# A change to a kernel

A Trainium2 kernel in raw Bass. Each change is traced through the code before it is run; then its result is given, and at the end why.

## The inputs

From the reference program:

~~~python
D_MODEL = 1024
BATCH = 1
SEQ = 512
DEPTH = 1
D_FF = 2816
FOX_HEADS = 8
FOX_HEAD_DIM = 64
FOX_WIDTH = FOX_HEADS * FOX_HEAD_DIM
Q_BLOCK = 128
GLA_HEADS = 4
GLA_DK = 64
GLA_DV = 128
GLA_KEY_WIDTH = GLA_HEADS * GLA_DK
GLA_VAL_WIDTH = GLA_HEADS * GLA_DV
GLA_GATE_RANK = 16
GLA_TAU = 16.0
GLA_CHUNK = 64
NORM_EPS = 1e-6
IN_SPLITS = [FOX_WIDTH, FOX_WIDTH, FOX_WIDTH, FOX_HEADS,
             GLA_KEY_WIDTH, GLA_KEY_WIDTH, GLA_VAL_WIDTH, GLA_GATE_RANK, GLA_VAL_WIDTH,
             D_MODEL, D_MODEL]
D_IN = sum(IN_SPLITS)
IN_OFFSETS = [sum(IN_SPLITS[:i + 1]) for i in range(len(IN_SPLITS) - 1)]
kernel_name = "hybrid_fox_gla_gated_macaron"
_drawn_inputs = setup_inputs
def setup_inputs(seed: int = 0) -> dict:
    key = jax.random.key(seed)
    ks = jax.random.split(key, 24)
    L = DEPTH
    def w(k, shape, fan_in):
        return jax.random.normal(k, shape, jnp.float32) * fan_in ** -0.5
    def gain(k, n):
        return 1.0 + 0.05 * jax.random.normal(k, (L, n), jnp.float32)
    return {
        "x": jax.random.normal(ks[0], (BATCH, SEQ, D_MODEL), jnp.float32),
        "ffn1_pre_g": gain(ks[1], D_MODEL),
        "ffn1_w_gate": w(ks[2], (L, D_MODEL, D_FF), D_MODEL),
        "ffn1_w_up": w(ks[3], (L, D_MODEL, D_FF), D_MODEL),
        "ffn1_w_down": w(ks[4], (L, D_FF, D_MODEL), D_FF),
        "ffn1_post_g": gain(ks[5], D_MODEL),
        "mix_pre_g": gain(ks[6], D_MODEL),
        "w_in": w(ks[7], (L, D_MODEL, D_IN), D_MODEL),
        "b_forget": 0.1 * jax.random.normal(ks[8], (L, FOX_HEADS), jnp.float32),
        "w_alpha_up": w(ks[9], (L, GLA_GATE_RANK, GLA_KEY_WIDTH), GLA_GATE_RANK),
        "b_alpha": 0.1 * jax.random.normal(ks[10], (L, GLA_KEY_WIDTH), jnp.float32),
        "gla_norm_g": gain(ks[11], GLA_VAL_WIDTH),
        "w_branch_fox": w(ks[12], (L, FOX_WIDTH, D_MODEL), FOX_WIDTH),
        "w_branch_gla": w(ks[13], (L, GLA_VAL_WIDTH, D_MODEL), GLA_VAL_WIDTH),
        "w_out": w(ks[14], (L, D_MODEL, D_MODEL), D_MODEL),
        "mix_post_g": gain(ks[15], D_MODEL),
        "ffn2_pre_g": gain(ks[16], D_MODEL),
        "ffn2_w_gate": w(ks[17], (L, D_MODEL, D_FF), D_MODEL),
        "ffn2_w_up": w(ks[18], (L, D_MODEL, D_FF), D_MODEL),
        "ffn2_w_down": w(ks[19], (L, D_FF, D_MODEL), D_FF),
        "ffn2_post_g": gain(ks[20], D_MODEL),
    }
def setup_inputs(seed=0):
    import zlib
    import numpy as np
    out = dict(_drawn_inputs(seed))
    spreads = {}
    factors = {'ffn2_post_g': 3.743}
    for name, (base, spread) in spreads.items():
        noise = np.random.default_rng([zlib.crc32(name.encode()), seed]).standard_normal(out[name].shape)
        drawn = base * np.exp(spread * noise) if base else spread * noise
        out[name] = __import__('jax').numpy.asarray(drawn.astype(out[name].dtype))
    for name, factor in factors.items():
        out[name] = (out[name] * factor).astype(out[name].dtype)
    return out
~~~

## The kernel

This version passes the check below. Parts that the changes do not touch are left out, as marked.

~~~python
from contextlib import ExitStack
import concourse.bass as bass
from concourse import mybir
F32 = mybir.dt.float32
F32R = mybir.dt.float32r
ACT = mybir.ActivationFunctionType
ALU = mybir.AluOpType
AX = mybir.AxisListType
P = 128
N = 512
D = 1024
FF = 2816
KD, KF, TT = D // P, FF // P, N // P
HALF = D // 2
UNIT = 1024
SLOTS = 4
EPS = 1e-6
FOX_H, FOX_D = 8, 64
GLA_H, GLA_DK, GLA_DV, CHUNK = 4, 64, 128, 64
# ... lines 20 to 25 left out
CLASSIC = 2
WARM = 8
QP = KF // 2 - CLASSIC
STEPS = 7
BLOCK_TILES = 8
BLOCK_UNITS = 2 * STEPS
DOWN_UNITS = BLOCK_UNITS + KF - BLOCK_TILES
FFN_UNITS = 4 * CLASSIC + STEPS * QP + DOWN_UNITS
# ... lines 34 to 38 left out
FIRST = (("k", 0), ("q", 0), ("k", 1))
FILLERS = (("q", 1), ("gq", 0), ("gq", 1), ("gk", 0), ("gk", 1), ("k", 2), ("q", 2), ("k", 3), ("q", 3),
           ("gr", 0), ("gr", 1), ("gr", 2), ("gr", 3))
FV_BANKS, GV_BANKS = (4, 5, 6, 7), (0, 1, 2, 3)
B_Z, B_S, B_PT, B_OT, B_FILL, B_GLA = 0, (4, 5), (7, 3), 0, 6, (1, 2)
U_STR = (U_FFN1 + 4 * CLASSIC, U_FFN2 + 4 * CLASSIC)
U_DOWN = (U_STR[0] + STEPS * QP, U_STR[1] + STEPS * QP)
U_END = U_DOWN[1] + DOWN_UNITS
# ... lines 47 to 53 stand in the diff
MASKED = -1e30
T_GV, T_GQ, T_GK, T_KST = 12, 16, 18, 20
T_OG = (T_GK, T_GQ, T_GK + 1, T_GQ + 1)
T_GR = (0, 1, 2, 3)
QS, KH, KL = (0, 1), (2, 4), (3, 5)
def slot(u):
    return u % SLOTS
def arrivals(u):
    return 16 * (u // SLOTS + 1 if u < U_MIX else CLASSIC + (u - U_MIX) // SLOTS + 1)
A_FFN1, A_OUT, A_FFN2 = 0, DOWN_UNITS, DOWN_UNITS + KD
A_FFN = (A_FFN1, A_FFN2)
TILES = 2
PAIRS = 2
def macaron_layer(nc, h_store, x_t, g1cols, x, w1g, w1u, w1d, g1post, gmpre, w_in, b_forget, w_alpha, b_alpha,
                  gla_g, w_bf, w_bg, w_out, gmpost, g2pre, w2g, w2u, w2d, g2post, out):
    with ExitStack() as ctx:
        def sb(name, shape, dt=F32):
            return ctx.enter_context(nc.sbuf_tensor(name, shape, dt))
        def sem(name):
            return ctx.enter_context(nc.semaphore(name))
        raw = sb("raw", [P, SLOTS, UNIT])
        w_hi = sb("w_hi", [P, SLOTS, UNIT], F32R)
        w_lo = sb("w_lo", [P, SLOTS, UNIT], F32R)
# ... lines 77 to 85 left out
        with ExitStack() as later:
            u_place = later.enter_context(nc.sbuf_tensor("u_place", [P, 2, KD, N], F32))
        u_hi = sb("u_hi", [P, KD, N], F32R)
        u_lo = sb("u_lo", [P, KD, N], F32R)
        with ExitStack() as later:
            qk = later.enter_context(nc.sbuf_tensor("qk", [P, 2, 6, N], F32R))
            later.enter_context(nc.sbuf_tensor("qk_rest", [P, T_KST - 12, N], F32))
# ... lines 93 to 98 left out
        scr = sb("scr", [P, 7 * 1024])
# ... lines 100 to 158 left out
        bank = ctx.enter_context(nc.psum_tensor("bank", [P, 8, HALF], F32))
        raw_in = [sem(f"raw_in{i}") for i in range(SLOTS)]
# ... lines 161 to 170 left out
        hi_ready, lo_ready, unit_used = sem("hi_ready"), sem("lo_ready"), sem("unit_used")
        a_hi_ready, a_lo_ready = sem("a_hi_ready"), sem("a_lo_ready")
        silu_ready, hidden_ready = sem("silu_ready"), sem("hidden_ready")
# ... lines 174 to 200 left out
        ms_out, og_ready = sem("ms_out"), sem("og_ready")
        gr_e, gr_ready = sem("gr_e"), sem("gr_ready")
        og_raw, og_hi_ready = sem("og_raw"), sem("og_hi_ready")
        og_lo_ready, merged = sem("og_lo_ready"), sem("merged")
        gate_sig, gate_mul = sem("gate_sig"), sem("gate_mul")
        out_done = sem("out_done")
        y_half, half_ms, half_ve, half_scaled, h_half = (
# ... lines 208 to 214 stand in the diff
            sem("w_sum"), sem("snap_done"), sem("quad_ready"), sem("quad_silu"), sem("quad_hidden"))
        steps = [(hh, qb) for hh in range(FOX_H) for qb in range(TT)]
        NS = len(steps)
        gla_steps = [("kst", 0), ("kst", 1)]
        for j in range(2):
            gla_steps += [("attn", 2 * j), ("attn", 2 * j + 1), ("kv", 2 * j), ("kv", 2 * j + 1),
                          ("o", 2 * j), ("ms", 2 * j), ("o", 2 * j + 1), ("ms", 2 * j + 1)]
        cum = scr[:, 2048:2560]
# ... lines 223 to 226 left out
        def pt_block(part, s):
            hh, qb = steps[s]
            first, step = (qb + 1, TT + 1) if hh % 2 == 0 else ((TT + 1) * (TT - 1 - qb), TT + 2)
            return pt[:, part, first:first + step * qb + 1:step, :]
        def pt_row(part, hh, kb):
            first = (TT + 1) * kb + kb + 1 if hh % 2 == 0 else (TT + 1) * (TT - 1 - kb)
            return pt[:, part, first:first + TT - kb, :].rearrange("p b c -> p (b c)")
# ... lines 234 to 273 left out
        def w_block(layer, q, f, kh):
            return region(layer, q)[:, :, kh * KD // 2:(kh + 1) * KD // 2, f * P:(f + 1) * P]
# ... lines 276 to 278 left out
        def w_slot(w, u):
            return w[:, slot(u), :].rearrange("p (m k c) -> p m k c", m=2, k=KD // 2)
        SUMS = {"S3": 1, "S1": 2, "S2": 3, "S4": 4}
        def summed(layer, q, name):
            return w_sum, 4 * (layer * (QP + 2) + q) + SUMS[name]
        def block_sums(layer):
            return 4 * (layer * (QP + 2) + QP)
        def parts(layer, q):
            return 3 * (layer * (QP + 1) + q)
        def pair_arrived(layer, q):
            return pair_in[q % 2], 32 * (layer * ((QP + 1 - q % 2) // 2) + q // 2 + 1)
        def str_unit(layer, q, n):
            return U_STR[layer] + STEPS * q + n
        def y_pair(q):
            return bank[:, BY[q % 2][0]:BY[q % 2][1] + 1, 0:TOK]
        w_pair, x_pair = bank[:, BW[0]:BW[1] + 1, 0:TOK], bank[:, BX[0]:BX[1] + 1, 0:TOK]
        def classic_bank(layer, j):
            return (0, 1, 2, 3, 0, 1, 2, 3)[j] if layer else (0, 1, 2, 3, 6, 7, 2, 3)[j]
# ... lines 297 to 317 stand in the diff
            return ACT_PLACES[n][:, 2 * half:2 * half + 2, :]
# ... lines 319 to 325 stand in the diff
        @block.sync
        def _(sp):
            def free(u, i=0):
                sp.wait_ge(lo_ready, i + (u - SLOTS + 1))
            def load(u, src, dst=None, i=0):
                free(u, i)
                dst = raw[:, slot(u), :] if dst is None else dst
                sp.dma_start(dst, src).then_inc(raw_in[slot(u)], 16)
            def tiles(u):
                return raw[:, slot(u), :].rearrange("p (k c) -> p k c", k=KD)
            def first_load(j):
                f = j // 2 * P
                sp.dma_start(tiles(j), kmajor((w1g, w1u)[j % 2], slice(f, f + P))).then_inc(raw_in[slot(j)], 16)
            def ffn_loads(layer, u0, wg, wu, wd, peel):
                for j in range(peel, 4 * CLASSIC):
                    f = j // 2 * P
                    load(u0 + j, kmajor((wg, wu)[j % 2], slice(f, f + P)), tiles(u0 + j))
                if layer:
                    sp.wait_ge(normed_ready, 2 * TT)
                    sp.dma_start(h_store, h[:, :, :]).then_inc(h_kept, 16)
                for q in range(QP):
                    if q == 0:
                        sp.wait_ge(*((lo_ready, U_STR[1]) if layer else (pre_ms, TT)))
                    elif q == 1:
                        sp.wait_ge(*((h_kept, 32) if layer else (lo_ready, U_STR[0])))
                    else:
                        sp.wait_ge(lo_ready, str_unit(layer, q - 2, STEPS))
# ... lines 353 to 375 stand in the diff
                        sp.dma_start(h[:, :, :], x.rearrange("(t p) d -> p t d", p=P)).then_inc(h_back, 16)
                    sp.dma_start(raw_down(layer, n), wd[n * P:(n + 1) * P, :]).then_inc(down_arrived(layer, n)[0], 16)
            def first_part(j, k0, k1, done):
                src = kmajor((w1g, w1u)[j], slice(0, P))
                sp.dma_start(tiles(j)[:, k0:k1, :], src[:, k0:k1, :]).then_inc(done, 16)
            first_part(0, 0, 2, w0_in[0])
            first_part(1, 0, 2, w0_in[1])
# ... lines 383 to 386 left out
            for t in range(TT):
                sp.dma_start(h[:, t, :], x[t * P:(t + 1) * P, :]).then_inc(x_in[t], 16)
            ffn_loads(0, U_FFN1, w1g, w1u, w1d, SLOTS)
            free(U_SMALL)
            st = raw[:, slot(U_SMALL), 0:KD * SMALL].rearrange("p (k c) -> p k c", k=KD)
            sp.dma_start(st[:, :, 0:FOX_H], kmajor(w_in, slice(C_FL, C_FL + FOX_H))).then_inc(raw_in[slot(U_SMALL)], 16)
            sp.dma_start(st[:, :, ALR:ALR + RANK], kmajor(w_in, slice(C_AL, C_AL + RANK))).then_inc(second_in[0], 16)
            for u in range(U_MIX + 1, U_GATE):
                if u == U_MIX + 8:
                    sp.wait_ge(normed_ready, TT)
                    sp.dma_start(h_store, h[:, :, :]).then_inc(h_kept, 16)
                if u == U_MIX + 4:
                    sp.wait_ge(y_scaled, TT)
                    sp.dma_start(w_al[ALR:ALR + RANK, :], w_alpha).then_inc(w_al_in, 16)
                if u in plain:
                    load(u, kmajor(w_in, slice(plain[u], plain[u] + P)), tiles(u))
                else:
                    first, col = (U_FV, C_FV) if u < U_GV else (U_GV, C_GV)
# ... lines 405 to 407 left out
            with sp.Fori(0, KD // 4) as i:
                for m in range(4):
# ... lines 410 to 415 left out
                    sp.dma_start(tiles(u + 2)[:, 0:4, :], kmajor(w_bf, bass.ds(col, P))).then_inc(raw_in[slot(u + 2)], 16)
                    sp.dma_start(tiles(u + 2)[:, 4:8, :], kmajor(w_bg, bass.ds(col, P))).then_inc(second_in[m % 2], 16)
            sp.wait_ge(h_kept, 16)
            sp.wait_ge(pv_done, FOX_H)
            sp.dma_start(h[:, :, :], h_store).then_inc(h_back, 16)
            for k in range(KD):
                if k == 2:
                    free(U_OUT + k)
                    for c, arrived in ((0, raw_in[slot(U_OUT + k)]), (HALF, second_in[0])):
                        sp.dma_start(raw[:, slot(U_OUT + k), c:c + HALF],
                                     w_out[k * P:(k + 1) * P, c:c + HALF]).then_inc(arrived, 16)
# ... lines 427 to 429 left out
            for t in range(TT - 1):
                sp.wait_ge(h_new, 8 + t + 1)
                sp.dma_start(out[t * P:(t + 1) * P, :], h[:, t, :]).then_inc(out_done, 16)
            for c in range(2):
                cols = slice(c * HALF, (c + 1) * HALF)
# ... lines 435 to 438 left out
        def _(act):
# ... lines 440 to 483 left out
            def boundary(b, u_next, small_next=False):
                r, q, half = TT * (b - 1), TT * b, b != 2
# ... lines 486 to 499 left out
                post_sq(r + 2, 2, half)
# ... lines 501 to 504 left out
                post_sq(r + 3, 3, half)
# ... lines 506 to 510 left out
            def pair_hi(layer, q, n):
                u = str_unit(layer, q, n)
                act.wait_ge(*pair_arrived(layer, q))
                if n in (1, 2, 4, 6):
                    act.wait_ge(*summed(layer, q, {1: "S3", 2: "S2", 4: "S1", 6: "S4"}[n]))
                act.wait_ge(unit_used, u - SLOTS + 1)
                nc.scalar.activation(w_slot(w_hi, u), w_source(layer, q, n), ACT.Copy).then_inc(hi_ready, 1)
            def block_hi(layer, d):
                u, (n, half) = U_DOWN[layer] + d, divmod(d, 2)
# ... lines 520 to 526 stand in the diff
                    act.wait_ge(act_sum, 4 * layer + ACT_SUM[n])
                else:
# ... lines 529 to 536 stand in the diff
                    last = nc.scalar.activation(block_snaps(n)[tt], bank[:, (DY, DW, DY)[n][tt], :], ACT.Copy)
                last.then_inc(snap_done, 1)
            def down_hi(layer, d):
                if d < BLOCK_UNITS:
                    return block_hi(layer, d)
                n, u = d - BLOCK_UNITS + BLOCK_TILES, U_DOWN[layer] + d
                act.wait_ge(*down_arrived(layer, n))
                act.wait_ge(unit_used, u - SLOTS + 1)
                nc.scalar.activation(w_hi[:, slot(u), :], raw_down(layer, n), ACT.Copy).then_inc(hi_ready, 1)
                act.wait_ge(quad_hidden, 3 * (layer * QP + n // 2 - CLASSIC) + 3)
                split_a(u, arena[:, n, :])
            def snapshot(layer, q, n, src):
                done = 3 * (layer * QP + q)
                act.wait_ge(unit_used, str_unit(layer, q, n + 1))
                if done:
                    act.wait_ge(quad_ready, parts(layer, q) - 3 + n + 1)
                nc.scalar.activation(snaps[:, n, :, :], src, ACT.Copy).then_inc(snap_done, 1)
            def silu_quads(layer, q, n):
                done = 3 * (layer * QP + q)
                tile = (both[:, 0, 0, 0:TOK], both[:, 0, 1, :], both[:, 0, 0, TOK:N])[n]
                src = tile
                if layer == 0:
                    act.wait_ge(quad_scaled, done + n + 1)
                elif n < 2:
                    act.wait_ge(quad_ready, parts(layer, q) + (1, 3)[n])
                else:
                    src = bank[:, BY[q % 2][0], 0:TOK]
                    act.wait_ge(unit_used, str_unit(layer, q, STEPS))
                    act.wait_ge(quad_hidden, done)
# ... lines 566 to 651 left out
            def heads_rounded(kind, p, src):
                for e in range(2):
                    rows = slice(FOX_D * e, FOX_D * e + FOX_D)
# ... lines 655 to 659 left out
            def second_queries(p):
                act.wait_ge(q_hi, 2 * p + 2)
                act.wait_ge(queries_padded, 2 * p + 2)
                for e in range(2):
                    rows = slice(FOX_D * e, FOX_D * e + FOX_D)
                    act.dma_start(second_query(p, e)[rows].bitcast(F32),
                                  heads_of(p, QS[e])[rows].bitcast(F32)).then_inc(q_spread[p], 16)
            def spread_keys(p):
                act.wait_ge(k_hi, 2 * p + 2)
                for e in range(2):
                    rows, other = slice(FOX_D * e, FOX_D * e + FOX_D), slice(FOX_D * (1 - e), FOX_D * (1 - e) + FOX_D)
# ... lines 671 to 718 left out
            for sl in range(SLOTS_B):
# ... lines 720 to 767 left out
                for g in gla_slots.get(sl, ()):
# ... lines 769 to 773 left out
                    if kind == "attn":
# ... lines 775 to 779 left out
                        for c in range(2):
                            rows = slice(c * CHUNK, (c + 1) * CHUNK)
# ... lines 782 to 839 left out
        def _(dve):
# ... lines 841 to 858 left out
            def uT_rest(q, t):
                dve.wait_ge(uT_hi, q - TT + 1)
                cols = slice(t * P, (t + 1) * P)
# ... lines 862 to 870 left out
            def add(r, t):
# ... lines 872 to 877 left out
            def boundary(b, u_next):
                r, q = TT * (b - 1), TT * b
                if b == 3:
# ... lines 881 to 884 left out
                    for c in range(2):
                        cols = slice(c * HALF, (c + 1) * HALF)
                        dve.wait_ge(half_ms, c + 1)
                        V.tensor_tensor(scaled[:, cols], bank[:, 6 + c, :], g_post[:, cols], ALU.mult).then_inc(half_scaled, 1)
                    dve.wait_ge(post_rstd, r + TT)
                    dve.wait_ge(half_scaled, 2)
                    for c in range(2):
                        cols = slice(c * HALF, (c + 1) * HALF)
                        V.scalar_tensor_tensor(h[:, TT - 1, cols], scaled[:, cols], rstd_post[:, r + TT - 1:r + TT],
                                               h[:, TT - 1, cols], ALU.mult, ALU.add).then_inc(h_half, 1)
# ... lines 895 to 915 left out
            def pair_sum_of(layer, q, name):
                a11, a12, a21, a22 = [w_block(layer, q, f, kh) for f in range(2) for kh in range(2)]
                out, x, y, op = {"S3": (s3_sum, a11, a21, ALU.subtract), "S1": (a21, a21, a22, ALU.add),
                                 "S2": (a11, a21, a11, ALU.subtract), "S4": (a12, a12, a11, ALU.subtract)}[name]
                if name == "S3":
                    dve.wait_ge(*pair_arrived(layer, q))
                    if q:
                        dve.wait_ge(lo_ready, str_unit(layer, q - 1, 2))
                elif name == "S1":
                    dve.wait_ge(*summed(layer, q, "S3"))
                elif name == "S2":
                    dve.wait_ge(*summed(layer, q, "S1"))
                    dve.wait_ge(lo_ready, str_unit(layer, q, 1))
                else:
                    dve.wait_ge(*summed(layer, q, "S2"))
                    dve.wait_ge(lo_ready, str_unit(layer, q, 4))
                V.tensor_tensor(out, x, y, op).then_inc(w_sum, 1)
            def pair_lo(layer, q, n):
                u = str_unit(layer, q, n)
                dve.wait_ge(hi_ready, u + 1)
                V.tensor_tensor(w_slot(w_lo, u), w_source(layer, q, n), w_slot(w_hi, u).bitcast(F32),
# ... lines 937 to 961 stand in the diff
                V.tensor_tensor(w_lo[:, slot(u), :], down_half(layer, D_QUARTER[n], half),
                                w_hi[:, slot(u), :].bitcast(F32), ALU.subtract).then_inc(lo_ready, 1)
                dve.wait_ge(a_hi_ready, A_FFN[layer] + d + 1)
                V.tensor_tensor(a_slot(a_lo, u), act_half(n, half), a_slot(a_hi, u).bitcast(F32),
                                ALU.subtract).then_inc(a_lo_ready, 1)
            def block_quads(layer, n):
                snap, dst, src = ((0, DX, DX), (1, DZ, DY), (2, DW, DW))[n]
                dve.wait_ge(unit_used, U_DOWN[layer] + 2 * n + 8)
                dve.wait_ge(snap_done, parts(layer, QP) + (1, 3, 3)[n])
                for tt in range(2):
                    last = V.tensor_tensor(bank[:, dst[tt], :], block_snaps(snap)[tt], bank[:, src[tt], :], ALU.add)
                last.then_inc(quad_ready, 1)
# ... lines 974 to 992 stand in the diff
                done = 3 * (layer * QP + q)
                dve.wait_ge(unit_used, str_unit(layer, q, n + 4))
                dve.wait_ge(snap_done, parts(layer, q) + snap + 1)
                if done:
                    dve.wait_ge(quad_hidden, done - 3 + (2, 1, 1)[n])
                V.tensor_tensor(dst, snaps[:, snap, :, :], src, ALU.add).then_inc(quad_ready, 1)
            def quad_scale(q, n):
                done = 3 * q
                tile, r = ((both[:, 0, 0, 0:TOK], rstd_all[:, 0:TOK]), (both[:, 0, 1, :], rstd_all),
                           (both[:, 0, 0, TOK:N], rstd_all[:, TOK:N]))[n]
                src = tile
                if n < 2:
                    dve.wait_ge(quad_ready, done + (1, 3)[n])
                else:
                    src = bank[:, BY[q % 2][0], 0:TOK]
                    dve.wait_ge(unit_used, str_unit(0, q, STEPS))
                    if q:
                        dve.wait_ge(quad_hidden, done)
                V.tensor_tensor(tile, src, r, ALU.mult).then_inc(quad_scaled, 1)
            def quad_mul(layer, q, n):
                f, done = 2 * (q + CLASSIC), 3 * (layer * QP + q)
                dve.wait_ge(quad_silu, done + (2, 1, 3)[n])
                if n == 0:
                    V.tensor_tensor(arena[:, f + 1, :], both[:, 0, 1, :], both[:, 1, 1, :], ALU.mult).then_inc(quad_hidden, 1)
                elif n == 1:
                    V.tensor_tensor(arena[:, f, 0:TOK], both[:, 0, 0, 0:TOK], both[:, 1, 0, 0:TOK],
                                    ALU.mult).then_inc(quad_hidden, 1)
                else:
                    V.tensor_tensor(arena[:, f, TOK:N], both[:, 0, 0, TOK:N], bank[:, BY[q % 2][1], 0:TOK],
                                    ALU.mult).then_inc(quad_hidden, 1)
            def t_lo(layer, n, t):
                dve.wait_ge(t_hi_ready, 4 * layer + n + 1)
                V.tensor_tensor(tc[:, t, 1, :, :], t_sum[:, t, :, :], tc[:, t, 0, :, :].bitcast(F32),
                                ALU.subtract).then_inc(t_lo_ready, 1)
            def quarter(a, kh, th):
                return a[:, kh * KD // 2:(kh + 1) * KD // 2, th * TOK:(th + 1) * TOK]
            def token_whole(layer, m):
                kh, th = ((0, 1), (1, 1), (0, 0), (1, 0))[m]
# ... lines 1031 to 1034 left out
                V.tensor_tensor(quarter(u_sum, kh, th), quarter(u_hi, kh, th).bitcast(F32),
                                quarter(u_lo, kh, th).bitcast(F32), ALU.add).then_inc(u_whole, 1)
            def token_sum(layer, m):
# ... lines 1038 to 1043 left out
                V.tensor_tensor(t_sum[:, t, :, :], x, y, ALU.subtract).then_inc(t_whole, 1)
            def ffn(u0, layer):
# ... lines 1046 to 1048 left out
                for j in range(4 * CLASSIC):
# ... lines 1050 to 1054 left out
                    if jj % 2 == 0 and layer == 0:
                        dve.wait_ge(unit_used, u0 + j + 1)
                        if i:
                            dve.wait_ge(hidden_ready, PAIRS + j // 2 - 1)
                        V.tensor_tensor(silu[:, jj // 2, :], bank[:, classic_bank(layer, j), :], rstd_all, ALU.mult).then_inc(z_scaled, 1)
                    if jj % 2:
                        dve.wait_ge(unit_used, u0 + j + 1)
                        dve.wait_ge(silu_ready, 2 * CLASSIC * layer + j // 2 + 1)
                        V.tensor_tensor(arena[:, j // 2, :], silu[:, jj // 2, :], bank[:, classic_bank(layer, j), :],
                                        ALU.mult).then_inc(hidden_ready, 1)
                    if i < CLASSIC - 1:
                        if layer:
                            split(u0 + j + 4)
                        elif jj % 2:
# ... lines 1069 to 1072 left out
                    if jj == 0:
                        pair_sum_of(layer, 0, "S3")
                        pair_sum_of(layer, 0, "S1")
                    pair_lo(layer, 0, jj)
                    if jj == 0:
                        pair_sum_of(layer, 0, "S2")
                    if jj == 3:
                        pair_sum_of(layer, 0, "S4")
                for q in range(QP):
                    last = q == QP - 1
                    for n in range(STEPS):
# ... lines 1084 to 1089 stand in the diff
                            quad_mul(layer, q - 1, 1)
                        if 1 <= n <= 3:
                            pair_lo(layer, q, n + 3)
                            if n == 1 and q:
# ... lines 1094 to 1107 stand in the diff
                                    pair_sum_of(layer, q + 1, "S2")
                if layer == 0:
                    quad_scale(QP - 1, 2)
                for n in range(3):
                    quad_mul(layer, QP - 1, n)
                for d in range(3, DOWN_UNITS):
                    down_lo(layer, d)
            V.memset(eps_t[:, :], 4 * EPS).then_inc(merged, TILES)
            V.memset(bias_small[:, :], 0.0).then_inc(bias_set, 1)
            V.memset(c_neg[:, :].bitcast(F32), 0.0)
            V.memset(mean_g[:, :].bitcast(F32), 1.0 / GLA_DV).then_inc(hidden_ready, PAIRS)
# ... lines 1119 to 1122 left out
            def u_pair(n):
                for k in (2 * n, 2 * n + 1):
                    dve.wait_ge(u0_hi, k + 1)
                    V.scalar_tensor_tensor(u_lo[:, k, :], xt[:, k, :], g1[:, k:k + 1], u_hi[:, k, :].bitcast(F32),
                                           ALU.mult, ALU.subtract).then_inc(u0_lo, 1)
            def first_lo(j):
                dve.wait_ge(w0_hi, j + 1)
                V.tensor_tensor(w_lo[:, j, 0:2 * P], raw[:, j, 0:2 * P], w_hi[:, j, 0:2 * P].bitcast(F32),
                                ALU.subtract).then_inc(w0_lo, 1)
            def rest_lo(j):
                dve.wait_ge(hi_ready, j + 1)
                V.tensor_tensor(w_lo[:, j, 2 * P:UNIT], raw[:, j, 2 * P:UNIT], w_hi[:, j, 2 * P:UNIT].bitcast(F32),
                                ALU.subtract).then_inc(lo_ready, 1)
# ... lines 1136 to 1152 left out
            def heads_rest(kind, p, src):
                for e in range(2):
                    rows, other = slice(FOX_D * e, FOX_D * e + FOX_D), slice(FOX_D * (1 - e), FOX_D * (1 - e) + FOX_D)
                    if kind == "k":
                        dve.wait_ge(keys_padded, 4)
                        dve.wait_ge(k_hi, 2 * p + e + 1)
                        V.tensor_tensor(heads_of(p, KL[e])[rows], bank[rows, src, :], heads_of(p, KH[e])[rows].bitcast(F32),
                                        ALU.subtract).then_inc(k_lo, 1)
                    else:
                        dve.wait_ge(q_hi, 2 * p + e + 1)
                        V.scalar_tensor_tensor(heads_of(p, QS[e])[other], bank[rows, src, :], FOX_D ** -0.5,
                                               heads_of(p, QS[e])[rows].bitcast(F32), ALU.mult, ALU.subtract).then_inc(q_lo, 1)
            for s in range(INPUT):
# ... lines 1166 to 1185 left out
                if s == 4:
# ... lines 1187 to 1189 left out
                    for j in range(2):
                        for n in range(NCH):
                            cols = slice(n * CHUNK, (n + 1) * CHUNK)
# ... lines 1193 to 1322 left out
        def _(pe):
# ... lines 1324 to 1362 left out
            def last_tile(u0):
                toks = slice((TT - 1) * P, TT * P)
                for c in range(2):
                    cols = slice(c * HALF, (c + 1) * HALF)
# ... lines 1367 to 1397 left out
            def moving(n, part, k):
                if n in (0, 3, 6):
                    kh, th = {0: (0, 0), 3: (1, 0), 6: (1, 1)}[n]
                    return (u_hi, u_lo)[part][:, kh * KD // 2 + k, th * TOK:(th + 1) * TOK]
                return tc[:, {1: T_3, 2: T_2, 4: T_1, 5: T_4}[n], part, k, :]
            def product(layer, q, n, m):
                u = str_unit(layer, q, n)
                b = (BY[q % 2], BW, BY[q % 2], BX, BY[q % 2], BW, BY[q % 2])[n][m]
                dst, first = bank[:, b, 0:TOK], n in (0, 1, 3)
# ... lines 1407 to 1412 left out
            def ffn(u0, layer):
# ... lines 1414 to 1423 left out
                for q in range(QP):
                    done = parts(layer, q)
# ... lines 1426 to 1446 left out
                def block_product(d):
                    n, half = divmod(d, 2)
# ... lines 1449 to 1462 left out
                    for tt in range(2):
                        dst = bank[:, D_BANKS[n][tt], :]
                        for kk in range(2):
                            toks = slice(kk * TOK + tt * P, kk * TOK + (tt + 1) * P)
                            cols = slice(kk * HALF, (kk + 1) * HALF)
# ... lines 1468 to 1529 left out
            for s in range(4, INPUT):
# ... lines 1531 to 1539 left out
                first, banks = (U_FV, FV_BANKS) if v < U_GV else (U_GV, GV_BANKS)
# ... lines 1541 to 1554 left out
            for sl in range(SLOTS_B):
# ... lines 1556 to 1577 left out
                for g in gla_slots.get(sl, ()):
# ... lines 1579 to 1598 left out
                    if kind == "attn":
                        rows = slice(64 * (n % 2), 64 * (n % 2) + 64)
# ... lines 1601 to 1605 left out
                    if kind == "kv":
                        j, part_n = n // 2, n % 2
                        pe.wait_ge(kst_copied, 2)
                        for c in range(part_n, NCH - 1, 2):
                            rows = slice(CHUNK * part_n, CHUNK * part_n + CHUNK)
# ... lines 1611 to 1616 left out
                    if kind == "o":
# ... lines 1618 to 1623 left out
                        for c in range(1, NCH):
                            cols = slice(c * CHUNK, (c + 1) * CHUNK)
# ... lines 1626 to 1671 left out
            for k in range(4):
                weights(U_OUT + k)
                pe.wait_ge(a_lo_ready, A_OUT + k + 1)
# ... lines 1675 to 1683 left out
        def _(pool):
            G = nc.gpsimd
            G.memset(half_neg[:, :], -0.5).then_inc(const_step, 1)
            G.memset(ident[:, :], 0.0).then_inc(const_step, 1)
            G.memset(arena[:, 0, 0:P], 0.0).then_inc(const_step, 1)
            sel = arena[:, 1, 0:2 * FOX_H]
            G.memset(sel, 0.0).then_inc(const_step, 1)
# ... lines 1691 to 1696 left out
            for n in range(2):
                if n:
                    pool.wait_ge(const_step, 6 + n)
                G.affine_select(out=selv, in_=selv, compare_op=ALU.not_equal, fill=1.0, base=-32 * n,
                                pattern=[[-1, FOX_H], [0, 2]], channel_multiplier=1).then_inc(const_step, 1)
            def power(n, ve, rstd, stepped, ready):
                c = slice(n, n + 1)
                pool.wait_ge(stepped, n + 1)
                G.tensor_tensor(rstd[:, c], ve[:, c], half_neg[:, :], ALU.pow).then_inc(ready, 1)
            def pre(n):
                c = slice(n, n + 1)
                pool.wait_ge(pre_ms, n + 1)
                G.tensor_scalar(ve_pre[:, c], ms_pre[:, c], EPS, None, ALU.add).then_inc(pre_ve, 1)
                power(n, ve_pre, rstd_pre, pre_ve, pre_rstd)
            def post(n, half):
                c = slice(n, n + 1)
                pool.wait_ge(post_ms, n + 1)
                if n < TT:
                    pool.wait_ge(eps_set, 1)
                    G.tensor_tensor(ve_post[:, c], ms_post[:, c], eps_pre[:, c], ALU.add).then_inc(post_ve, 1)
                else:
                    G.tensor_scalar(ve_post[:, c], ms_post[:, c], 4 * EPS if half else EPS, None, ALU.add).then_inc(post_ve, 1)
                power(n, ve_post, rstd_post, post_ve, post_rstd)
            def between(b, half):
# ... lines 1721 to 1750 stand in the diff
                    G.memset(second_query(p, e).bitcast(F32), 1.0).then_inc(queries_padded, 1)
            def spread_gates(p):
                for e in range(2):
                    row, hh = FOX_D * (1 - e), 2 * p + e
                    G.dma_start(qk[row:row + 2, p % 2, KL[e], :].bitcast(F32),
                                c_neg[hh:hh + 33:32, :].bitcast(F32)).then_inc(c_spread[p], 16)
            pool.wait_ge(unit_used, U_MIX)
            for b in range(2):
                for e in range(2):
                    G.memset(qk[:, b, KL[e], :].bitcast(F32), 0.0).then_inc(keys_padded, 1)
# ... lines 1761 to 1766 left out
            G.memset(scr[:, 1280:2304], 0.0).then_inc(intra_zeroed, 1)
# ... lines 1768 to 1774 left out
            for n in range(GLA_H):
                pool.wait_ge(attn_copied, 2 * n + 2)
                for c in range(2):
                    rows = slice(c * CHUNK, (c + 1) * CHUNK)
                    blk = intra[rows, n % 2, :, rows]
                    G.affine_select(out=blk, in_=blk, compare_op=ALU.is_ge, fill=0.0, base=0,
                                    pattern=[[0, TT], [1, CHUNK]], channel_multiplier=-1).then_inc(attn_masked, 1)
            pool.wait_ge(og_lo_ready, GLA_H)
            pool.wait_ge(fox_lo, FOX_H // 2)
            G.dma_start(g_pre, gain(g2pre)).then_inc(g_pre_in, 16)
            G.dma_start(g_post, gain(gmpost)).then_inc(g_post_in, 16)
# ... lines 1786 to 1793 stand in the diff
            G.tensor_scalar(ve_half[:, 0:1], ms_half[:, 0:1], 4 * EPS, None, ALU.add).then_inc(half_ve, 1)
            pool.wait_ge(half_ms, 2)
            pool.wait_ge(half_ve, 1)
            G.tensor_tensor(ve_half[:, 1:2], ve_half[:, 0:1], ms_half[:, 1:2], ALU.add).then_inc(half_ve, 1)
            pool.wait_ge(half_ve, 2)
            n = 3 * TT - 1
            G.tensor_tensor(rstd_post[:, n:n + 1], ve_half[:, 1:2], half_neg[:, :], ALU.pow).then_inc(post_rstd, 1)
# ... lines 1801 to 1823 left out
~~~

## The check

Each version is built for the chip and then run in the instruction-level simulator with its race detector on. The run must end, and the outputs must be finite and agree with the reference within bounds. A version can fail by a data race, a semaphore race, a deadlock, NaN or inf, wrong values, a read of memory that it has not written, or a refusal by the build. The simulator fills memory that was never written with NaN and refuses most reads of bytes that still belong to an earlier tile.

## Change 1, to the kernel above

~~~diff
--- before.py
+++ after.py
@@ -47,7 +47,7 @@
 TOK = N // 2
 DY, DX, DW, DZ = (1, 3), (0, 2), (4, 6), (5, 7)
 D_BANKS = (DY, DW, DY, DX, DY, DW, DY)
-D_QUARTER = ("11", "12", "11", "21", "12", "21", "22")
+D_QUARTER = ("11", "12", "T2", "21", "12", "21", "22")
 D_SUM = {1: 1, 2: 3, 4: 5, 5: 7}
 BY, BW, BX = ((4, 5), (2, 3)), (6, 7), (0, 1)
 T_3, T_2, T_1, T_4 = range(4)
@@ -208,7 +208,7 @@
             sem("y_half"), sem("half_ms"), sem("half_ve"), sem("half_scaled"), sem("h_half"))
         pair_in = [sem("pair_in0"), sem("pair_in1")]
         down_in = [sem(f"down_in{i}") for i in range(SLOTS)]
-        block_in = {name: sem(f"block_in{name}") for name in ("early", "12a", "12b", "21")}
+        block_in = {name: sem(f"block_in{name}") for name in ("11", "early", "21")}
         act_sum = sem("act_sum")
         eps_set, u_whole, t_whole, t_hi_ready, t_lo_ready = sem("eps_set"), sem("u_whole"), sem("t_whole"), sem("t_hi_ready"), sem("t_lo_ready")
         w_sum, snap_done, quad_ready, quad_silu, quad_hidden = (
@@ -297,21 +297,23 @@
         def down_unit(n):
             return BLOCK_UNITS + n - BLOCK_TILES
         def raw_down(layer, n):
-            return raw[:, slot(U_DOWN[layer] + down_unit(n)), :]
-        DOWN_LOADS = [sum(slot(U_DOWN[0] + BLOCK_UNITS + m) == b for m in range(KF - BLOCK_TILES)) for b in range(SLOTS)]
+            return raw[:, slot(n - BLOCK_TILES), :]
+        DOWN_LOADS = [sum(slot(m) == b for m in range(KF - BLOCK_TILES)) for b in range(SLOTS)]
         def down_arrived(layer, n):
-            b = slot(U_DOWN[layer] + down_unit(n))
+            b = slot(n - BLOCK_TILES)
             return down_in[b], 16 * (layer * DOWN_LOADS[b] + (n - BLOCK_TILES) // SLOTS + 1)
         def down_quarter(layer, name):
             early, late = [(raw_b, raw[:, :, :].rearrange("p s n -> p (s n)"))[(layer + m) % 2 == 0] for m in range(2)]
-            place, first = {"11": (early, 0), "22": (early, 1), "12": (late, 0), "21": (late, 1)}[name]
+            place, first = {"12": (early, 0), "22": (early, 1), "T2": (late, 0), "21": (late, 1)}[name]
             return place[:, first * 2 * UNIT:(first + 1) * 2 * UNIT]
         def down_half(layer, name, half):
+            if name == "11":
+                return scr[:, (0, 4608)[half]:(1024, 5632)[half]]
             return down_quarter(layer, name)[:, half * UNIT:(half + 1) * UNIT]
         def hidden_quarter(th, kh):
             return arena[:, 4 * kh:4 * kh + 4, th * TOK:(th + 1) * TOK]
-        act_2 = u_place[:, 0, 0:4, TOK:N]
-        ACT_PLACES = (hidden_quarter(0, 0), hidden_quarter(1, 0), act_2, hidden_quarter(0, 1), hidden_quarter(0, 0),
+        act_2, act_1 = u_place[:, 0, 0:4, TOK:N], u_place[:, 1, 0:4, TOK:N]
+        ACT_PLACES = (hidden_quarter(0, 0), hidden_quarter(1, 0), act_2, hidden_quarter(0, 1), act_1,
                       hidden_quarter(1, 1), hidden_quarter(0, 1))
         ACT_SUM = {1: 1, 2: 2, 4: 3, 6: 4}
         def act_half(n, half):
@@ -319,7 +321,7 @@
         def a_slot(a, u):
             return a[:, slot(u), :].rearrange("p (k n) -> p k n", k=2)
         def block_snaps(n):
-            return [u_place[:, 1, 2 * n + tt, :] for tt in range(2)]
+            return [u_place[:, n // 2, 4 + 2 * (n % 2) + tt, :] for tt in range(2)]
         def kmajor(w, cols):
             return w[:, cols].rearrange("(k p) c -> p k c", p=P)
         block = ctx.enter_context(nc.Block())
@@ -353,23 +355,27 @@
                     cols = slice((q + CLASSIC) * 2 * P, (q + CLASSIC + 1) * 2 * P)
                     for m, w in enumerate((wg, wu)):
                         sp.dma_start(region(layer, q)[:, m, :, :], kmajor(w, cols)).then_inc(pair_in[q % 2], 16)
-                def block_load(name, k0, k1, done):
+                def block_load(name, half, dst, done):
                     kh, c = int(name[0]) - 1, int(name[1]) - 1
-                    dst = down_quarter(layer, name).rearrange("p (k c) -> p k c", k=4)
-                    rows, cols = slice((4 * kh + k0) * P, (4 * kh + k1) * P), slice(c * HALF, (c + 1) * HALF)
-                    sp.dma_start(dst[:, k0:k1, :], kmajor(wd[rows, :], cols)).then_inc(block_in[done], 16)
-                sp.wait_ge(lo_ready, str_unit(layer, QP - 2, STEPS))
-                block_load("11", 0, 4, "early")
-                block_load("22", 0, 4, "early")
+                    rows = slice((4 * kh + 2 * half) * P, (4 * kh + 2 * half + 2) * P)
+                    sp.dma_start(dst.rearrange("p (k c) -> p k c", k=2),
+                                 kmajor(wd[rows, :], slice(c * HALF, (c + 1) * HALF))).then_inc(block_in[done], 16)
+                def block_loads(names, done):
+                    for name in names:
+                        for half in range(2):
+                            block_load(name, half, down_half(layer, name, half), done)
+                sp.wait_ge(lo_ready, str_unit(layer, QP - 1, 2))
+                block_loads(("12", "22"), "early")
+                block_loads(("11",), "11")
                 sp.wait_ge(lo_ready, str_unit(layer, QP - 1, STEPS))
-                block_load("12", 0, 2, "12a")
-                block_load("12", 2, 4, "12b")
-                block_load("21", 0, 4, "21")
+                block_loads(("21",), "21")
                 for n in range(BLOCK_TILES, KF):
                     if n < BLOCK_TILES + SLOTS:
-                        sp.wait_ge(lo_ready, U_DOWN[layer] + BLOCK_UNITS)
+                        sp.wait_ge(lo_ready, U_DOWN[layer] + (12 if layer else 10 if n < BLOCK_TILES + 2 else 14))
                     else:
                         sp.wait_ge(lo_ready, U_DOWN[layer] + down_unit(n) - SLOTS + 1)
+                    if n == BLOCK_TILES + SLOTS:
+                        sp.wait_ge(lo_ready, U_DOWN[layer] + BLOCK_UNITS)
                     if n == BLOCK_TILES + SLOTS and layer:
                         sp.dma_start(h[:, :, :], h_store).then_inc(h_back, 16)
                     elif n == BLOCK_TILES + SLOTS:
@@ -520,7 +526,8 @@
                 if n in D_SUM:
                     act.wait_ge(w_sum, block_sums(layer) + D_SUM[n] + half)
                 else:
-                    act.wait_ge(*((block_in["21"], 16 * (layer + 1)) if n == 3 else (block_in["early"], 32 * (layer + 1))))
+                    name = {0: "11", 3: "21", 6: "early"}[n]
+                    act.wait_ge(block_in[name], 16 * (4 if n == 6 else 2) * (layer + 1))
                 act.wait_ge(unit_used, u - SLOTS + 1)
                 nc.scalar.activation(w_hi[:, slot(u), :], down_half(layer, D_QUARTER[n], half), ACT.Copy).then_inc(hi_ready, 1)
                 if n in ACT_SUM:
@@ -529,8 +536,8 @@
                     act.wait_ge(hidden_ready, PAIRS + 2 * CLASSIC * (layer + 1))
                     act.wait_ge(quad_hidden, 3 * (layer * QP + 2))
                 nc.scalar.activation(a_slot(a_hi, u), act_half(n, half), ACT.Copy).then_inc(a_hi_ready, 1)
-                if half and 5 <= d <= 9:
-                    block_snapshot(layer, (d - 5) // 2)
+                if d in (3, 7, 9):
+                    block_snapshot(layer, (3, 7, 9).index(d))
             def block_snapshot(layer, n):
                 act.wait_ge(unit_used, U_DOWN[layer] + 2 * n + 2)
                 for tt in range(2):
@@ -937,25 +944,37 @@
                                 ALU.subtract).then_inc(lo_ready, 1)
             def block_weights(layer, name, half):
                 d0 = U_DOWN[layer]
-                r11, r12, r21, r22 = [down_half(layer, q, half) for q in ("11", "12", "21", "22")]
+                r11, r12, r21, r22, t2 = [down_half(layer, q, half) for q in ("11", "12", "21", "22", "T2")]
                 first = {"T3": 1, "T2": 3, "T1": 5, "T4": 7}[name]
                 if name == "T3":
-                    dve.wait_ge(block_in["early"], 32 * (layer + 1))
-                    dve.wait_ge(block_in[("12a", "12b")[half]], 16 * (layer + 1))
+                    dve.wait_ge(block_in["early"], 64 * (layer + 1))
                     out, x, y, op = r12, r22, r12, ALU.subtract
                 elif name == "T2":
                     dve.wait_ge(w_sum, block_sums(layer) + 1 + half)
-                    dve.wait_ge(lo_ready, d0 + half + 1)
-                    out, x, y, op = r11, r12, r11, ALU.add
+                    dve.wait_ge(block_in["11"], 32 * (layer + 1))
+                    dve.wait_ge(lo_ready, str_unit(layer, QP - 1, STEPS))
+                    out, x, y, op = t2, r12, r11, ALU.add
                 elif name == "T1":
                     dve.wait_ge(w_sum, block_sums(layer) + 3 + half)
                     dve.wait_ge(lo_ready, d0 + 2 + half + 1)
-                    out, x, y, op = r12, r22, r11, ALU.subtract
+                    out, x, y, op = r12, r22, t2, ALU.subtract
                 else:
                     dve.wait_ge(w_sum, block_sums(layer) + 3 + half)
                     dve.wait_ge(lo_ready, d0 + 6 + half + 1)
-                    out, x, y, op = r21, r21, r11, ALU.subtract
+                    out, x, y, op = r21, r21, t2, ALU.subtract
                 V.tensor_tensor(out, x, y, op).then_inc(w_sum, 1)
+            def act_sum_of(layer, name):
+                a11, a21, a12, a22 = [hidden_quarter(th, kh) for kh in range(2) for th in range(2)]
+                out, x, y, op = {"S3": (a21, a11, a21, ALU.subtract), "S2": (act_2, a22, a21, ALU.subtract),
+                                 "S1": (act_1, act_2, a11, ALU.add), "S4": (a12, a12, act_2, ALU.subtract)}[name]
+                if name == "S3":
+                    dve.wait_ge(hidden_ready, PAIRS + 2 * CLASSIC * (layer + 1))
+                    dve.wait_ge(quad_hidden, 3 * (layer * QP + 2))
+                elif name == "S4":
+                    dve.wait_ge(a_lo_ready, A_FFN[layer] + 8)
+                else:
+                    dve.wait_ge(act_sum, 4 * layer + ACT_SUM[2 if name == "S2" else 4] - 1)
+                V.tensor_tensor(out, x, y, op).then_inc(act_sum, 1)
             def block_lo(layer, d):
                 u, (n, half) = U_DOWN[layer] + d, divmod(d, 2)
                 dve.wait_ge(hi_ready, u + 1)
@@ -974,19 +993,23 @@
             def down_lo(layer, d):
                 if d < BLOCK_UNITS:
                     block_lo(layer, d)
-                    for name, half in {3: (("T2", 0), ("T2", 1)), 4: (("T1", 0),), 5: (("T1", 1),), 6: (("T4", 0),),
-                                       7: (("T4", 1),)}.get(d, ()):
+                    for name, half in {1: (("T2", 0),), 2: (("T2", 1),), 5: (("T1", 0), ("T1", 1)), 7: (("T4", 0),),
+                                       8: (("T4", 1),)}.get(d, ()):
                         block_weights(layer, name, half)
-                    if d in (11, 13):
-                        block_quads(layer, (d - 11) // 2)
+                    if d == 10:
+                        act_sum_of(layer, "S4")
+                    if d == 9:
+                        block_quads(layer, 0)
+                    if d == 11:
+                        block_quads(layer, 1)
+                    if d == 13:
+                        block_quads(layer, 2)
                     return
                 n, u = d - BLOCK_UNITS + BLOCK_TILES, U_DOWN[layer] + d
                 dve.wait_ge(hi_ready, u + 1)
                 V.tensor_tensor(w_lo[:, slot(u), :], raw_down(layer, n), w_hi[:, slot(u), :].bitcast(F32),
                                 ALU.subtract).then_inc(lo_ready, 1)
                 split_a(A_FFN[layer] + d, u, arena[:, n, :])
-                if d == BLOCK_UNITS + 1:
-                    block_quads(layer, 2)
             def quads(layer, q, n):
                 snap, dst, src = ((0, both[:, :, 0, 0:TOK], x_pair), (1, both[:, :, 1, TOK:N], y_pair(q)),
                                   (2, both[:, :, 1, 0:TOK], w_pair))[n]
@@ -1084,6 +1107,8 @@
                         if n == 0 and q:
                             if layer == 0:
                                 quad_scale(q - 1, 2)
+                            if 3 <= q <= 5:
+                                act_sum_of(layer, ("S3", "S2", "S1")[q - 3])
                             pair_lo(layer, q, 3)
                             pair_sum_of(layer, q, "S4")
                             quad_mul(layer, q - 1, 0)
@@ -1094,14 +1119,14 @@
                                 quad_mul(layer, q - 1, 2)
                             if n > 1 and not last:
                                 pair_sum_of(layer, q + 1, ("S3", "S1")[n - 2])
+                            elif n > 1:
+                                block_weights(layer, "T3", n - 2)
                         if n >= 4:
                             quads(layer, q, n - 4)
                             if layer == 0 and n != 5:
                                 quad_scale(q, n // 6)
                             if last:
                                 down_lo(layer, n - 4)
-                                if n >= 5:
-                                    block_weights(layer, "T3", n - 5)
                             else:
                                 pair_lo(layer, q + 1, n - 4)
                                 if n == 4:
@@ -1721,30 +1746,15 @@
                 for t in range(TT):
                     post(TT * b + t, half)
                     pre(TT * (b + 1) + t)
-            def act_sums_early(layer):
-                a21, a11, a22 = hidden_quarter(1, 0), hidden_quarter(0, 0), hidden_quarter(1, 1)
-                pool.wait_ge(hidden_ready, PAIRS + 2 * CLASSIC * (layer + 1))
-                pool.wait_ge(quad_hidden, 3 * (layer * QP + 2))
-                G.tensor_tensor(a21, a11, a21, ALU.subtract).then_inc(act_sum, 1)
-                pool.wait_ge(act_sum, 4 * layer + 1)
-                G.tensor_tensor(act_2, a22, a21, ALU.subtract).then_inc(act_sum, 1)
-            def act_sums_late(layer):
-                a11, a12 = hidden_quarter(0, 0), hidden_quarter(0, 1)
-                pool.wait_ge(act_sum, 4 * layer + 2)
-                pool.wait_ge(a_lo_ready, A_FFN[layer] + 2)
-                G.tensor_tensor(a11, act_2, a11, ALU.add).then_inc(act_sum, 1)
-                pool.wait_ge(a_lo_ready, A_FFN[layer] + 8)
-                G.tensor_tensor(a12, a12, act_2, ALU.subtract).then_inc(act_sum, 1)
             for t in range(TT):
                 pre(t)
             pool.wait_ge(pre_ve, TT)
             G.tensor_scalar(eps_pre[:, :], ve_pre[:, 0:TT], 4 * EPS, None, ALU.mult).then_inc(eps_set, 1)
             pool.wait_ge(t_whole, 4)
             G.dma_start(g_post, gain(g1post)).then_inc(g_post_in, 16)
-            act_sums_early(0)
             pool.wait_ge(quad_hidden, 3 * QP)
+            pool.wait_ge(w_sum, block_sums(0) + 4)
             G.dma_start(g_pre, gain(gmpre)).then_inc(g_pre_in, 16)
-            act_sums_late(0)
             between(0, True)
             def pad_query(p):
                 for e in range(2):
@@ -1786,8 +1796,6 @@
             between(1, False)
             pool.wait_ge(y_scaled, 2 * TT)
             G.dma_start(g_post, gain(g2post)).then_inc(g_post_in, 16)
-            act_sums_early(1)
-            act_sums_late(1)
             for t in range(TT - 1):
                 post(2 * TT + t, True)
             pool.wait_ge(half_ms, 1)
~~~

### Trace

1. Hunks in order.
- D_QUARTER[2] becomes "T2". block_in loses "12a" and "12b" and gains "11".
- `raw_down`, DOWN_LOADS and `down_arrived` index raw by `slot(n - BLOCK_TILES)`.
- Quarter "11" moves to scr 0:1024 and 4608:5632, and T2 gets its own quarter. act_1 is added, and `block_snaps` moves within u_place.
- sp: block loads go by halves, with new waits for them and for the first four down tiles.
- ACT: counts on block_in, and snapshots after d = 3, 7, 9.
- DVE: new `block_weights` waits, and `act_sum_of` replaces the Pool sums (act_sum). block_quads run at d = 9, 11, 13, T3 at n = 2, 3 and T2 at d = 1, 2.
- Pool: both act sum functions go. One w_sum wait is added before g_pre.

2. Constants. KF = 22, QP = 9, BLOCK_UNITS = 14, DOWN_UNITS = 28. Units start at 0 (`first_load(j)` uses `tiles(j)`, `rest_lo` waits hi_ready j+1). So U_STR[0] = 8, U_DOWN[0] = 8 + 63 = 71, and the last FFN1 unit is 98. FFN_UNITS = 99.

3. block_in counts. "early" takes 12 and 22, two halves each: 64 per layer. T3 waits 64*(layer+1), and ACT n = 6 waits 16*4*(layer+1). "11" and "21" take 32 each, and ACT waits 16*2*(layer+1). All agree.

4. Do the weight sums still follow w_sum order? S4 of q = 8 comes at n = 0, so w_sum is 36 in layer 0. T3 at n = 2, 3 gives 37, 38; T2 at d = 1, 2 gives 39, 40; T1 twice at d = 5 gives 41, 42; T4 at d = 7, 8 gives 43, 44. D_SUM {1:1, 2:3, 4:5, 5:7} matches. T1 overwrites r12 only after `lo_ready, d0 + 2 + half + 1`, when T3 has been split. T2 writes the late region after lo_ready reaches U_DOWN, when pair 8 is split. Values match the old in-place sequence.

5. DVE act sums. S3 at q = 3 needs quad_hidden 6, already given by q = 0 and 1. S2 waits act_sum 1, S1 waits 2, and S4 at d = 10 waits a_lo_ready 8 units in. act_2 and act_1 lie in u_place[:, 0 or 1, 0:4, TOK:N], which is the place of the u_hi/u_lo quarter (kh 0, th 1). `moving` reads quarters (0,0), (1,0) and (1,1) only. The Pool waits that left guarded the same bytes, and the DVE calls carry them.

6. Snapshots. New places are u_hi rows 4..7 and u_lo rows 4, 5. Each waits `unit_used, U_DOWN + 2 * n + 2`, after the pair products, so those quarters are dead. block_quads 0 at d = 9 needs units 0..7 used, quads 1 needs 0..9, and quads 2 at d = 13 needs 0..11. The DVE has split all of these by then. Banks DX, then DZ with DY, then DW differ from what PE writes in the next product. The PE waits and the full ACT order are left out. No printed cycle appears.

7. scr for "11". Who else holds scr 0:1024 and 4608:5632 is left out. The load follows `lo_ready, str_unit(layer, QP - 1, 2)`, which is also the guard for reuse of s3_sum. The g_pre load now waits w_sum + 4, after T2 has read "11". Nothing printed fails here.

8. First four down tiles. In layer 0 early is raw: "12" in slots 0, 1 and "22" in slots 2, 3. Tiles 8, 9 wait lo_ready U_DOWN + 10 (T1, d = 8, 9 split), and 10, 11 wait + 14. In layer 1 raw holds T2 and 21, last used at d = 11, with wait + 12. These hold.

9. Later down tiles. Tile n waits `U_DOWN + down_unit(n) - SLOTS + 1`, so tile n-4 is split, and it had the same slot. Middle trip n = 14: slot 2, wait 71 + 17 = 88, tile 10 is unit 87, split. Counts: slots 0, 1 get 4 loads and slots 2, 3 get 3, agreeing with DOWN_LOADS.

10. Does the unit after the last down tile still find its slot free? Before, tile n sat in slot(85 + n - 8), the slot of its own unit. Now it sits in slot(n - 8), one lower. The last four:
- n = 18: unit 95, slot 2
- n = 19: unit 96, slot 3
- n = 20: unit 97, slot 0
- n = 21: unit 98, slot 1

11. sp goes from `ffn_loads(0, ...)` to `free(U_SMALL)`, then into `raw[:, slot(U_SMALL), 0:KD * SMALL]`. The plain loop starts at U_MIX + 1, so the small unit is U_MIX. That constant's line is left out, but lo_ready counts one per unit, so the unit after 98 is 99, slot 3. `free(99)` waits lo_ready 99 - 4 + 1 = 96, which says units 0..95 are split. Slot 3 now holds tile 19, unit 96, whose lo is the increment to 97.

12. Does another wait close that gap? sp's own last wait in the loop, n = 21, is lo_ready 71 + 27 - 3 = 95, weaker. Nothing else stands between that DMA issue and `free(U_SMALL)`. The ACT reader, `activation(w_hi[:, slot(u), :], raw_down(layer, n), ...)` for unit 96, and the DVE reader `V.tensor_tensor(w_lo..., raw_down(layer, n), ...)` come after the DVE increment to 96 or beside it. The DMA write is ordered after neither.

13. The same gap repeats. Unit 100 goes to slot 0 with lo_ready 97, while tile 20 (unit 97) needs 98. Unit 101 goes to slot 1 with 98, while tile 21 (unit 98) needs 99. Unit 102, slot 2, is safe against tile 18. The Trainium skill (architecture page) states that engines run in parallel and meet only through semaphores, so no queue order helps sp against ACT and DVE.

14. Weighing. Counts, sums, banks and act places hold as printed. The slot shift leaves the first mixer loads into raw slots 3, 0 and 1 one lo_ready short of the last reads of down tiles 19, 20 and 21. The missing order exists on every schedule, so a race report is forecast before any value could be compared; wrong values would be only a timing-dependent consequence.

Verdict before the run: it fails with a data race (chance of passing: 6 in 100).

### Result

The version failed with a data race.

~~~text
RaceCondition: Single-core race (core 0)
WRITE(raw) without proper synchronization with prior op WRITE(raw) that updates down_in3 to 48, but this WRITE only waited on down_in3 >= 32. Both are SDMA packets (numbered per (queue, engine) ring, over the whole run, in the order their producers registered them): prior is packets on HWDGE queue of SP (qSPDynamicHW) engines 0,1,2,3,4,5,6,7,8,9,10,11,12,13,14,15 (#52 on engine 0); current is packets on HWDGE queue of SP (qSPDynamicHW) engines 0,1,2,3,4,5,6,7,8,9,10,11,12,13,14,15 (#55 on engine 0): same ring (engine 0), but no packet from #52 up to (not including) #55 carries DMB or WB, and a [cut]
Prior Instruction I-132 :  SP DMACopy wait:S[lo_ready]>=93 out=[dt.float32@raw_set+3072:[[4096, 128], [1, 1024]]] in=[dt.float32@in_ffn1_w_down_set+2490368:[[1024, 128], [1, 1024]]] queue=qSPDynamicHW mode=Copy oob_is_err=True cce_op=AluOpType.bypass single_packet=False ant_dge_precooked=True  update:S[down_in3]+=16
Current Instruction I-138 :  SP DMACopy wait:S[lo_ready]>=96 out=[dt.float32@raw_set+3072:[[4096, 128], [48, 8], [1, 8]]] in=[dt.float32@in_w_in_set+1536:[[5144, 128], [658432, 8], [1, 8]]] queue=qSPDynamicHW mode=Copy oob_is_err=True cce_op=AluOpType.bypass single_packet=False ant_dge_precooked=True  update:S[raw_in3]+=16
~~~

## Trying a fix

Step 11 found this fault. Prior I-132 is tile 19's load (2490368 = 19 * 128 * 1024, slot 3); current I-138 is the `U_SMALL` load, waiting 96 where unit 96's split needs 97. Steps 12-13's other tails need 98 and 99: one wait for 99 covers all three.

~~~diff
--- before.py
+++ after.py
@@ -394,5 +394,5 @@
                 sp.dma_start(h[:, t, :], x[t * P:(t + 1) * P, :]).then_inc(x_in[t], 16)
             ffn_loads(0, U_FFN1, w1g, w1u, w1d, SLOTS)
-            free(U_SMALL)
+            sp.wait_ge(lo_ready, U_DOWN[0] + DOWN_UNITS)
             st = raw[:, slot(U_SMALL), 0:KD * SMALL].rearrange("p (k c) -> p k c", k=KD)
             sp.dma_start(st[:, :, 0:FOX_H], kmajor(w_in, slice(C_FL, C_FL + FOX_H))).then_inc(raw_in[slot(U_SMALL)], 16)
~~~

`U_DOWN[0] + DOWN_UNITS` is 71 + 28 = 99, so tiles 19, 20 and 21 have landed and been read before the mixer writes slots 3, 0 and 1. All their loads are issued earlier, so no printed cycle arises. No mixer load follows layer 1's tail. The remaining risk is a hidden fault in the scr places of "11" or in left-out PE waits, which the early stop could have masked. Chance of passing: 73 in 100.

The patched version passed the check.

The run confirms that the missing order before the mixer loads was the fault and that one wait supplies it; the patched version was not run on a chip. The patch cures it and keeps the whole change. It orders slightly more than slot 3 needs: 97 is enough there, yet the `U_SMALL` load now waits for 99, the count that the load into slot 1 needs. The message names slot 3 alone; that slots 0 and 1 need 98 and 99 rests on the recount in step 13 and on mixer load lines that are partly left out, and the run does not test them apart.

## Why change 1 failed

The rule is the code's own: a load into a slot must wait for the split of that slot's last tenant. `free(u)` takes unit u-4 to be that tenant. The kernel before the change kept this true with `slot(U_DOWN[layer] + down_unit(n))`, which left tile 18, unit 95, in slot 3.

A chip could be harmed too: the Trainium skill's DMA page says that sharing an engine or queue does not guarantee that an earlier DMA has finished writing when a later one completes, and that the completion semaphore gives the order.

The trace in hindsight. Steps 10 to 12 decided it. The trace argued from the ACT and DVE readers, while the message names the two DMA writes; the same missing increment lies behind both. Step 13's overlaps for tiles 20 and 21 recount correctly, and the patched version's wait covers them.

Step 5 is false where it says "The Pool waits that left guarded the same bytes, and the DVE calls carry them". The wait `a_lo_ready, A_FFN[layer] + 2` is carried by no DVE call. It guarded a11 as a destination, and S1 now writes `act_1`, so the wait is no longer needed for that.

Steps 6 and 7 rested partly on left-out PE, ACT and scr lines. The patched version keeps those edits and passes, which settles them for the simulator only.

To carry over. When a change renumbers which ring slot a tile uses, recompute for the next phase's first loads which tile last held each slot, and check that a wait before each load, the unit-based free wait or another, covers that tile's own unit.
